# A change to a kernel

A Trainium2 kernel in raw Bass. Each change is traced through the code before it is run; then its result is given, and at the end why.

## The inputs

From the reference program:

~~~python
D_MODEL = 1024
BATCH = 1
SEQ = 256
DEPTH = 2
CTX_LEN = 256
GRID_W = 64
N_EVEN = (DEPTH + 1) // 2
N_ODD = DEPTH // 2
EPS = 1e-6
MLA_HEADS = 8
QK_NOPE = 64
QK_ROPE = 32
QK_HEAD = QK_NOPE + QK_ROPE
V_HEAD = 64
Q_LORA = 256
KV_LORA = 128
MLA_WIDTH = MLA_HEADS * V_HEAD
ROPE_BASE = 10000.0
ATTN_BLOCK = 128
S5_WIDTH = 512
S5_GROUP = 16
S5_GROUPS = S5_WIDTH // S5_GROUP
S5_STATE = 64
S5_MIN_STEP = 1e-3
S5_MAX_STEP = 1e-1
EVEN_IN = Q_LORA + KV_LORA + QK_ROPE + S5_WIDTH
EVEN_OUT = MLA_WIDTH + S5_WIDTH
HY_WIDTH = D_MODEL
FILT_EMB = 33
FILT_BANDS = (FILT_EMB - 1) // 2
FILT_HIDDEN = 64
SHORT_CONV = 3
HY_MIN_DECAY = -math.log(1e-2) / 1.5
HY_MAX_DECAY = -math.log(1e-2) / 0.3
N_EXPERTS = 64
TOP_K = 6
EXPERT_FF = 256
SHARED_FF = 256
ROUTE_SCALE = 2.5
MOE_BLOCK = 256
kernel_name = 'hybrid_mla_s5_hyena_moe_prefix_dit'
~~~

The reference program's inputs, by name, type and shape:

~~~text
x: float32 [1, 256, 1024]
c: float32 [1, 1024]
ctx: float32 [1, 256, 1024]
c_ctx: float32 [1024]
ada_w: float32 [2, 1024, 6144]
ada_b: float32 [2, 6144]
ev_w_in: float32 [1, 1024, 928]
mla_q_norm: float32 [1, 256]
mla_w_uq: float32 [1, 256, 768]
mla_kv_norm: float32 [1, 128]
mla_w_ukv: float32 [1, 128, 1024]
mla_q_qknorm: float32 [1, 96]
mla_k_qknorm: float32 [1, 96]
s5_lam_re: float32 [1, 2, 32, 64]
s5_lam_im: float32 [1, 2, 32, 64]
s5_log_step: float32 [1, 2, 32]
s5_b_re: float32 [1, 2, 32, 64, 16]
s5_b_im: float32 [1, 2, 32, 64, 16]
s5_c_re: float32 [1, 2, 32, 16, 64]
s5_c_im: float32 [1, 2, 32, 16, 64]
s5_d: float32 [1, 512]
s5_glu_w: float32 [1, 512, 512]
s5_glu_b: float32 [1, 512]
ev_w_out: float32 [1, 1024, 1024]
hy_w_in: float32 [1, 1024, 3072]
hy_conv_w: float32 [1, 3, 3072]
hy_conv_b: float32 [1, 3072]
hy_f_w1: float32 [1, 33, 64]
hy_f_b1: float32 [1, 64]
hy_f_w2: float32 [1, 64, 64]
hy_f_b2: float32 [1, 64]
hy_f_w3: float32 [1, 64, 2048]
hy_f_freq: float32 [1, 64]
hy_bias: float32 [1, 1024]
hy_w_out: float32 [1, 1024, 1024]
moe_router_w: float32 [2, 1024, 64]
moe_router_b: float32 [2, 64]
moe_w_gate: float32 [2, 64, 1024, 256]
moe_w_up: float32 [2, 64, 1024, 256]
moe_w_down: float32 [2, 64, 256, 1024]
moe_sh_gate: float32 [2, 1024, 256]
moe_sh_up: float32 [2, 1024, 256]
moe_sh_down: float32 [2, 256, 1024]
~~~

## The kernel

This version passes the check below. Parts that the changes do not touch are left out, as marked.

~~~python
import math
from contextlib import ExitStack
import numpy as np
import concourse.bass as bass
from concourse import mybir
F32 = mybir.dt.float32
U32 = mybir.dt.uint32
BF16 = mybir.dt.bfloat16
ALU = mybir.AluOpType
ACT = mybir.ActivationFunctionType
AX = mybir.AxisListType
P = 128
D = 1024
KD = D // P
L = 256
# ... lines 16 to 28 left out
NE, TOPK, FF = 64, 6, 256
ROUTE_SCALE = 2.5
HYW = 1024
FH, FE = 64, 33
# ... lines 33 to 43 stand in the diff
CTAB_STEPS = 24
DOWNS, SUMS = NG + 1, NG + 3
SPLIT = 3
SG = 4
NSETS = -(-NG // SG)
GU, HT, DN, ACC = 0, 1, 2, 4
# ... lines 50 to 52 left out
WEXP = KD * FF * 2 + (FF // P) * D
ADC = 512
NADC = 2 * 6 * D // ADC
# ... lines 56 to 69 left out
S5P, NS5P = offsets((("lre", NT5), ("lim", NT5), ("lst", NT5), ("br", NT5 * C5), ("bi", NT5 * C5),
                     ("cr", NT5 * C5), ("ci", NT5 * C5)))
CST, NCST = offsets((("ident", P), ("cos", L), ("sin", L), ("swap", QKH), ("eye16", C5), ("pick", 2 * HEADS - 1), ("fold", ROPE)))
# ... lines 73 to 86 stand in the diff
    def __call__(self, ins):
        self.n += 1
        ins.then_inc(self.own, 1)
        self.eng.wait_ge(self.own, self.n)
    def then(self, ins, name):
        self.counts[name] = self.counts.get(name, 0) + 1
        ins.then_inc(self.sem(name), 1)
        self.eng.wait_ge(self.sem(name), self.counts[name])
def program(nc, A):
    with ExitStack() as ctx:
        sems = {}
        def sem(name):
            if name not in sems:
                sems[name] = ctx.enter_context(nc.semaphore(name))
            return sems[name]
        NAR = 53200
        ar = ctx.enter_context(nc.sbuf_tensor("arena", [P, NAR], F32))
        ps = ctx.enter_context(nc.psum_tensor("ps", [P, 8, 512], F32))
# ... lines 105 to 130 left out
        hX = tiles(r_h, KD, L)
# ... lines 132 to 205 left out
        m2 = m1 + RING * WEXP
        wring = at(m1, RING * WEXP).rearrange("p (b n) -> p b n", b=RING)
# ... lines 208 to 216 left out
        sg, hh = at(m4 + L, FF), at(m4 + L + FF, FF)
        hT2 = tiles(m4 + L + 2 * FF, 2, P)
        r_mc = m4 + L + 2 * FF + 2 * P
# ... lines 220 to 222 left out
        selg = at(r_keep, 2 * SG * S).bitcast(BF16).rearrange("p (t g s) -> p t g s", t=2, g=SG)
        sel = at(r_sel, 4 * S).rearrange("p (b t s) -> p b t s", b=2, t=2)
        r_tab = r_sel + 4 * S
        pos = tiles(r_tab, 2, NE)
        rt = at(r_tab + 2 * NE, 4 * NE).rearrange("p (t e c) -> p t e c", t=2, c=2)
        wtab = at(r_tab + 6 * NE, NG)
# ... lines 229 to 232 left out
        order = at(r_tab + 8 * NE + 24, NE, 1).bitcast(U32)
        iota_last = at(r_tab + 9 * NE + 24, S)
        hot = [tiles(a, 2, P) for a in (r_sel, r_tab + 10 * NE + 24)]
        assert r_tab + 10 * NE + 24 + 2 * P <= rz
        def rt_at(i, n):
            base, first = (r_row, 0) if i < 16 else (r_keep + 8 * NE, 16) if i < 24 else (m2 + 2 * D, 24)
            return at(base + NE * (i - first), n)
# ... lines 240 to 242 left out
        NR = 4
        unsorted = rt_at(24, 2 * P).rearrange("p (k t) -> p k t", k=2)
        unsorted_t = rt_at(28, 2 * P).rearrange("p (k t) -> p k t", k=2)
        sorting = rt_at(32, P)
        loads, ahead = rt_at(34, NE), rt_at(35, NE)
        rank_at = rt_at(37, NE)
        own, rank, count, extent, crowded = (rt_at(0, NE)[:, i:i + 1] for i in range(5))
        oh_last = at(r_sel, L)
        rparts = rt_at(16, NE * NR).bitcast(BF16).rearrange("p (t e c) -> p t e c", t=2, c=NR)
        def mcst(name, i=0, n=None):
            a, w = MCST[name]
# ... lines 254 to 284 stand in the diff
            return ps[:, HT, a:a + 3 * NR * groups]
        def acc(k):
            return ps[:, ACC + k // 2, (k % 2) * L:(k % 2 + 1) * L]
        def most_tokens(li, eng):
            return eng.value_load(flags[:, li:li + 1], min_val=0, max_val=L + HALF)
# ... lines 290 to 317 left out
        HC = {"fc": h3 + 16384, "fs": h3 + 16640, "zemb": h3 + 17408, "ic": m2 + 4096, "is": m2 + 4608, "decay": m1}
# ... lines 319 to 332 left out
        def scol(li, j, k, m=0):
# ... lines 334 to 338 left out
        def near(i):
            return i - sum(j < i for j in FAR)
        def far_half(i, half):
            return tiles(FAR[i] + half * 4 * ADC, 4, ADC)
        def ada_chunk(pe, i):
            c, first, last_one = (i - FIRST, FIRST, LATER - 1) if i < LATER else (i - LATER, LATER + 1, NADC - 1)
# ... lines 345 to 351 left out
            if i in FAR:
                pe.wait_ge(sem("far_in"), 16 * (sum(j < i for j in FAR) + 1))
            for half in range(2):
                if i not in FAR:
                    pe.wait_ge(sem(f"ada_in{half}"), 16 * (near(i) - FIRST + 1))
                for k in range(4):
                    a = 2 * (GROUP - 1 - c)
                    w = far_half(i, half) if i in FAR else ada_half(i, half)
                    last = pe.matmul(ps[32 * k:32 * k + 2 * GROUP, 7, :], scz[:, 4 * half + k, a:a + 2 * GROUP], w[:, k],
                                     start=i == first and half == 0, stop=i == last_one and half == 1, skip_group_check=True)
# ... lines 362 to 393 left out
        def _(sp):
            def load(dst, src, name, n=16):
                sp.dma_start(dst, src).then_inc(sem(name), 16)
# ... lines 397 to 440 left out
            load(w_att[1], A["ev_w_out"][:, 1:4], "wout_in")
            ada_load(LATER - 1)
            sp.wait_ge(sem("pv_mm"), HEADS // 2)
# ... lines 444 to 452 stand in the diff
                load(at(r_mc, NMCST), A["mcst"], "rw_in")
            def moe_loads(li):
# ... lines 455 to 512 stand in the diff
                    load(hyw[:, 0], A["hy_w_in"][HYP[0]], "hyw_in0")
                sp.wait_ge(sem("dn_mm"), (li + 1) * DOWNS)
                sp.wait_ge(sem("hscr_out"), 16 * (li + 1))
                def more(s, i):
                    sp.wait_ge(sem(f"ov_d{li}"), i * OVD + OVD * NE * (s - 1) + 1)
                    e = sp.value_load(order[0:1, bass.ds(i, 1)], min_val=0, max_val=NE - 1)
# ... lines 519 to 525 stand in the diff
            sp.wait_ge(sem("att_mm"), 1)
            first_experts(0, (2,))
# ... lines 528 to 543 left out
            for name in ("ic", "is"):
# ... lines 545 to 557 left out
                ada_load((LATER + 4, LATER + 6, NADC - 1)[n - 3])
            sp.wait_ge(sem("hy_proj"), 4)
# ... lines 560 to 566 stand in the diff
            sp.wait_ge(sem("conv_mm"), KD)
            router_loads(1)
            sp.wait_ge(sem("conv_done"), 6)
            first_experts(1, (0,))
# ... lines 571 to 576 left out
        def _(pool):
# ... lines 578 to 587 left out
            ch.then(pool.tensor_copy(kh[NOPE:QKH], krl[NOPE:QKH].unsqueeze(1).broadcast_to([ROPE, HEADS, 2 * L])), "kr_copied")
# ... lines 589 to 600 left out
            a8, b8 = (v.unsqueeze(1).broadcast_to([P, XCH // 2, 2, NT5]) for v in (A8, B8))
# ... lines 602 to 604 left out
            for out in (est[:, 0:8], tree[:, 0:4], est[:, 0:2], st[:, 2:3]):
                n //= 2
                w1, w2 = wide[:, 0:n], wide[:, 8:8 + n]
                step(out, a.unsqueeze(1).broadcast_to([P, n, 2, NT5]), b.unsqueeze(1).broadcast_to([P, n, 2, NT5]),
# ... lines 609 to 619 left out
            def moe_pool(li):
# ... lines 621 to 625 left out
                pool.wait_ge(sem("tables_ready"), TABLES * (li + 1))
# ... lines 627 to 637 left out
        def _(pe):
            def mm(out, lhsT, rhs, start, stop, skip=False):
                return pe.matmul(out, lhsT, rhs, start=start, stop=stop, skip_group_check=skip)
            def idle_products(bank, n):
                for _ in range(n):
# ... lines 643 to 647 left out
            def token_norms(first, bank, use):
                for k in range(KD):
                    pe.wait_ge(sem("squared"), first + k + 1)
# ... lines 651 to 654 left out
            def spread_roots(bank, use):
                pe.wait_ge(sem("rr_ready"), use + 1)
                for t in range(2):
                    last = mm(ps[:, bank, L + t * P:L + (t + 1) * P], rr[:, t:t + 1].broadcast_to([P, P]), ident, True, True)
                last.then_inc(sem("norm_mm"), 1)
            def chunk_kernels(half):
# ... lines 661 to 666 left out
                for i in range(2):
                    for d in range(2):
                        j0 = 0 if d == 0 else 1
                        off = (2 * i + d) * TW
                        for b, tab in ((bdr, ctr), (bdi, ctn)):
# ... lines 672 to 857 left out
            def s5_outputs(p):
# ... lines 859 to 864 left out
                for d in range(2):
                    j0 = 1 - d
                    for r, tab in ((0, ctr), (1, ctn)):
                        for i in range(4):
                            for g in pair:
                                rows, gp = slice((g % 2) * N5, (g % 2 + 1) * N5), (8 * i + g) // 2
                                states = st[rows, 2:2 + XCH, r, 2 * gp] if d == 0 else stb[rows, :, r, gp]
                                last = mm(out_of(i, g), states, tab[rows, gp, d, j0:j0 + T5].rearrange("p j c -> p (j c)"), False, d == 1 and r == 1)
# ... lines 873 to 928 left out
            def moe_pe(li):
                def turn(out, in_, one, first):
                    return mm(out, in_, one, True, True) if first else pe.transpose(out, in_, one)
                def gate_up_of(n):
                    for k in range(KD):
                        if n == NG - 1 and k == KD // 2:
                            pe.wait_ge(sem("w_back"), 16 * 3 * (li + 1))
                        for c, rows in column_tiles(n):
                            last = mm(ps[rows, GU, :], xgT[n % 2][:, k, rows], gate_up(slot_of(c), k), k == 0, k == KD - 1)
# ... lines 938 to 940 left out
                def down_of(n, halves=range(2)):
                    for half in halves:
# ... lines 943 to 946 left out
                def pick_rows(n):
                    pe.wait_ge(sem("hot_ready"), li * NG + n + 1)
                    for k in range(KD):
                        for t in range(2):
                            last = mm(ps[:, DN + k // 4, (k % 4) * P:(k % 4 + 1) * P], rows_of[:, t, k * P:(k + 1) * P], hot[n % 2][:, t], t == 0, t == 1)
                    last.then_inc(sem("picked_mm"), 1)
                def to_tokens(n, ks):
                    for k in ks:
# ... lines 955 to 957 left out
                def last_to_tokens(ks):
                    for k in ks:
# ... lines 960 to 963 left out
                for k in range(KD):
                    pe.wait_ge(sem("hx_ready"), 2 * KD * li + k + 1)
                    last = mm(ps[NE * (k % 2):NE * (k % 2 + 1), 5, 0:L], rw[:, k], hX[:, k], k < 2, k >= KD - 2, skip=True)
                last.then_inc(sem("logits"), 1)
                def rows_turned(n):
                    t, c = n // 2, n % 2
                    for k in range(4):
                        last = pe.transpose(ps[:, n, k * P:(k + 1) * P], hX[:, 4 * c + k, t * P:(t + 1) * P], ident)
# ... lines 972 to 974 left out
                for t in range(2):
                    last = mm(ps[:, 5, L + t * NE:L + (t + 1) * NE], lt[:, t * P:(t + 1) * P], folded, True, True)
# ... lines 977 to 986 stand in the diff
                    for n in range(SG * q, min(SG * (q + 1), NG)):
                        c, m = columns_of(n)[0][0], len(columns_of(n))
                        for t in range(2):
                            last = mm(table_of(n)[:, 0:NR * m], selg[:, t, n % SG], rparts[:, t, c:c + m].rearrange("p e c -> p (e c)"), t == 0, t == 1, skip=True)
                    last.then_inc(sem("tab_mm"), 1)
                def shared_down(k):
                    for f in range(2):
                        last = mm(acc(k), w_down(SHARED, f, k // 4)[:, (k % 4) * P:(k % 4 + 1) * P], hTs[:, f], k == 0 and f == 0, False, skip=True)
                    return last
                shared_gate_up(0)
# ... lines 997 to 999 left out
                mm(ps[:, 0, 0:NE], mcst("tri"), m0, True, True)
                mm(ps[:, 0, NE:2 * NE], ones, m0, True, False)
                mm(ps[:, 0, NE:2 * NE], mcst("tri"), m1_, False, True)
                mm(ps[:, 0, 2 * NE:3 * NE], ones, m0, True, False)
                mm(ps[:, 0, 2 * NE:3 * NE], ones, m1_, False, True).then_inc(sem("route_mm"), 1)
                shared_gate_up(1, range(0, 4))
                pe.wait_ge(sem("route"), 4 * li + 2)
                for t in range(2):
                    last = pe.transpose(ps[:, 3, t * P:(t + 1) * P], unsorted[:, t], ident)
# ... lines 1009 to 1042 stand in the diff
                    if n >= 1:
                        pe.wait_ge(sem("h_done"), li * NG + n)
                    gate_up_of(n).then_inc(sem("gu_mm"), 1)
# ... lines 1046 to 1057 left out
                    if n < NSETS:
                        pe.wait_ge(sem("tables_ready"), TABLES * li + 2 + n)
# ... lines 1060 to 1070 left out
                    if t >= 0 and not whole(t):
                        pe.wait_ge(sem(f"w_dn{t % 2}"), 16 * down_loads(t, li))
                    if n == NG - 1:
                        down_of(n, (0,)).then_inc(sem("dn_mm"), 1)
                        down_of(n, (1,)).then_inc(sem("dn_mm"), 1)
                        break
                    down_of(n).then_inc(sem("dn_mm"), 1)
# ... lines 1078 to 1087 left out
                def more(s, i):
# ... lines 1089 to 1100 left out
                    for k in range(KD):
                        last = mm(ps[0:S, GU, :], xgT[0][:, k, 0:S], gate_up(0, k), k == 0, k == KD - 1)
# ... lines 1103 to 1123 left out
            def project(n, js=range(4)):
# ... lines 1125 to 1128 left out
                for m in range(js[0] * KD, (js[-1] + 1) * KD):
# ... lines 1130 to 1136 left out
                    last = mm(ps[:, 2 * (1 - n % 2) + j // 2, (j % 2) * L:(j % 2 + 1) * L], hyw[:, n % 3, k, j * P:(j + 1) * P], hX[:, k], k == 0 and j % 2 == 0, k == KD - 1, skip=True)
# ... lines 1138 to 1141 left out
            def halves(banks, mat, src, c, name):
# ... lines 1143 to 1235 left out
        def _(act):
# ... lines 1237 to 1370 left out
            def shifted(li, use, jsh):
                for k in range(KD):
                    act.wait_ge(sem("hx_scaled"), KD * use + k + 1)
                    f(hX[:, k], hX[:, k], ACT.Identity, bias=scol(li, jsh, k)).then_inc(sem("hx_ready"), 1)
            def moe_act(li):
# ... lines 1376 to 1389 left out
                act.wait_ge(sem("sh_gu"), 2 * li + 1)
                f(sgs, ps[:, 6, :], ACT.Silu).then_inc(sem("sh_sg"), 1)
                def picked_rows(n):
                    act.wait_ge(sem("picked_mm"), li * NG + n + 1)
                    f(xgT[n % 2][:, 0:4].rearrange("p k t -> p (k t)"), ps[:, DN, :], ACT.Copy).then_inc(sem("xt_act"), 1)
                picked_rows(0)
                for n in range(NG):
                    if n + 1 < NG and picked_ahead(n + 1):
                        picked_rows(n + 1)
                    act.wait_ge(sem("gu_mm"), li * NG + n + 1)
                    if n >= 1:
                        act.wait_ge(sem("h_done"), li * NG + n)
                    f(sg, ps[:, GU, 0:FF], ACT.Silu).then_inc(sem("sg_ready"), 1)
                    if n + 1 < NG and not picked_ahead(n + 1):
                        picked_rows(n + 1)
                    act.wait_ge(sem("dn_mm"), li * DOWNS + n + (1 if n < NG - 1 else 2))
# ... lines 1406 to 1412 left out
                def more(s, i):
                    act.wait_ge(sem(f"ov_p{li}"), i * OVP + OVP * NE * (s - 1) + 3)
                    f(sg[0:S], ps[0:S, GU, 0:FF], ACT.Silu).then_inc(sem(f"ov_a{li}"), 1)
# ... lines 1416 to 1466 left out
        def _(dve):
            ch = Chain(dve, sem("dve_chain"), sem)
            tt, ts, stt = dve.tensor_tensor, dve.tensor_scalar, dve.scalar_tensor_tensor
# ... lines 1470 to 1476 left out
            dve.tensor_reduce(cst("fold"), ident.rearrange("p (g m) -> p m g", m=ROPE), AX.X, ALU.add).then_inc(sem("cleared"), 1)
# ... lines 1478 to 1527 left out
            def normed(li, use, bank, jsh):
# ... lines 1529 to 1533 left out
                for k in range(KD):
                    stt(hX[:, k], xT[:, k], scol(li, jsh + 1, k), ps[:, bank, L:2 * L], M, M).then_inc(sem("hx_scaled"), 1)
            for k in range(KD):
                ts(hT[:, k, 0:L], hT[:, k, 0:L], scol(0, 1, k, 1), scol(0, 0, k, 1), M, AD).then_inc(sem("h_ctx"), 1)
# ... lines 1538 to 1575 left out
            def chunk_table(i):
                part, step = i // 6, i % 6
# ... lines 1578 to 1612 left out
            ch(tt(td, col("s5d", 0, GP, 32).rearrange("p (i q) -> p i q", q=4).unsqueeze(3).broadcast_to([32, 4, 4, C5]),
                  cst("eye16", 32).unsqueeze(1).unsqueeze(1).broadcast_to([32, 4, 4, C5]), M))
# ... lines 1615 to 1618 left out
            for half in range(2):
                dve.wait_ge(sem("kk_mm"), half + 1)
                src = ps[:, (0, 3)[half], :].rearrange("p (i d j c) -> p i d j c", d=2, j=T5, c=C5)
                gs = slice(2 * half, 2 * half + 2)
# ... lines 1623 to 1633 left out
            def rope(first, v):
                for b in range(4):
                    dve.wait_ge(sem("rot_mm"), first + b + 1)
                    ch.then(tt(turn_tmp[:, 2 * b:2 * b + 2], ps[0:QKH, turning[b], :].rearrange("p (h t) -> p h t", h=2),
                               cst("sin", QKH).unsqueeze(1).broadcast_to([QKH, 2, L]), M), "rope_done")
                ch(tt(v, v, cst("cos", QKH).unsqueeze(1).broadcast_to([QKH, HEADS, L]), M))
# ... lines 1640 to 1645 left out
            def pair_step(out, state, flipped, add, n):
                t1, t2 = wide[:, 0:n], out
                a, b = (v.unsqueeze(1).broadcast_to([P, n, 2, NT5]) for v in (A8, B8))
# ... lines 1649 to 1652 left out
            for n in range(2 * HEADS + 1):
                if n < 2 * HEADS:
                    dve.wait_ge(sem("scores_done"), n + 1)
                    ch(dve.tensor_reduce(at(r_st + 32, 1), ps[:, score_bank[n % 3], :], AX.X, ALU.max))
                    ch.then(ts(at(r_st + n, 1), at(r_st + 32, 1), -QKH ** -0.5, None, M), "max_done")
                if n >= 1:
# ... lines 1659 to 1661 left out
                    ch.then(ts(prob[:, k % 3], prob[:, k % 3], at(r_st + 33, 1), None, M), "prob_ready")
                if n in (2, 4):
                    half = slice((n - 2) * 4, (n - 2) * 4 + 8)
                    even, odd = est[:, XCH:NCH:2][:, half], est[:, XCH + 1:NCH:2][:, half]
                    flipped = est[:, XCH:NCH:2, ::-1][:, half]
                    a, b = (v.unsqueeze(1).broadcast_to([P, 8, 2, NT5]) for v in (A8, B8))
# ... lines 1668 to 1689 left out
            for li, j in ((0, 4), (1, 1)):
                ch(ts(mod[:, li, j], mod[:, li, j], 1.0, None, AD))
# ... lines 1692 to 1694 left out
            def moe_dve(li):
                normed(li, 2 * li, (4, 0)[li], 3)
# ... lines 1697 to 1705 stand in the diff
                dve.wait_ge(sem("rexp"), li + 1)
                ch(dve.memset(sorting, 0.0))
                def T(i, n=1):
                    return rt_at(i, NE * n)
                ch(ts(T(2, 2), T(2, 2), 1.0, None, AD))
# ... lines 1711 to 1713 left out
                def over_experts(v):
                    return v.unsqueeze(2).broadcast_to([P, 2, NE])
# ... lines 1716 to 1718 left out
                ch(tt(b_, s_, T(0).unsqueeze(1).broadcast_to([P, 2, NE]), AD))
# ... lines 1720 to 1722 left out
                ch(tt(eq, b_, over_experts(top[:, :, TOPK - 1]), ALU.is_equal))
                ch(dve.tensor_reduce(need, gt, AX.X, AD))
                ch(ts(need, need, -1.0, float(TOPK), M, AD))
# ... lines 1726 to 1730 left out
                ch(tt(w_, gt, s_, M))
                ch(dve.tensor_reduce(need, w_, AX.X, AD))
# ... lines 1733 to 1744 stand in the diff
                ch(dve.tensor_reduce(rank, ahead, AX.X, AD))
                for h in range(2):
# ... lines 1747 to 1770 stand in the diff
                          of_groups[:, :, :, 0].unsqueeze(3).broadcast_to([P, 2, n, S]), ALU.is_equal))
                    for t in range(2):
                        ins = tt(selg[:, t, g:g + n, S:].rearrange("p g (h s) -> p g h s", h=2), mcst("iota", 0, HALF).unsqueeze(1).unsqueeze(1).broadcast_to([P, n, 2, HALF]),
                                 of_groups[:, t, :, 1:3].unsqueeze(3).broadcast_to([P, n, 2, HALF]), ALU.is_equal)
                        ch(ins) if t == 0 else ch.then(ins, "sel_ready")
                def tables(q):
                    a, b = SG * q, min(SG * (q + 1), NG)
                    dve.wait_ge(sem("tab_mm"), NSETS * li + q + 1)
                    tab = table_of(a, b - a).rearrange("p (g c) -> p g c", c=3 * NR)
# ... lines 1780 to 1820 stand in the diff
                    ch(tt(small[:, t], small[:, t], shift[:, t], AD))
                def rest_of_rows(n):
                    dve.wait_ge(sem("y_act"), 2 * (li * NG + n) + 2)
                    tt(yb[:, 2], yr, yb[:, 1], SU).then_inc(sem("y_dve"), 1)
                for n in range(NG):
                    if n >= 1:
                        rest_of_rows(n - 1)
                    if n + 1 < NG and picked_ahead(n + 1):
                        picked_rows(n + 1)
                    if n >= 2:
                        dve.wait_ge(sem("sc_mm"), li * SUMS + n - 1)
                    ts(oh[:, n % 2] if n < NG - 1 else oh_last, mcst("iota", 0, L), tokf[:, n:n + 1], None, ALU.is_equal).then_inc(sem("oh_ready"), 1)
# ... lines 1833 to 1835 left out
                    stt(hh, sg, wtab[:, n:n + 1], ps[:, GU, FF:2 * FF], M, M).then_inc(sem("h_done"), 1)
                    if n + 1 < NG and not picked_ahead(n + 1):
                        picked_rows(n + 1)
                    if n + 2 < NG:
                        hot_columns(n + 2)
                    dve.wait_ge(sem("ht_mm"), li * NG + n + 1)
                    if n >= 1:
                        dve.wait_ge(sem("dn_mm"), li * DOWNS + n)
                    dve.tensor_copy(hT2.rearrange("p f t -> p (f t)"), ps[:, HT, 0:2 * P]).then_inc(sem("hT_ready"), 1)
                    if n == NG - 1:
                        dve.wait_ge(sem("dn_mm"), li * DOWNS + n + 1)
                        dve.tensor_copy(yr[:, 0:512], ps[:, DN, :]).then_inc(sem("y_dve"), 2)
                        break
                    dve.wait_ge(sem("dn_mm"), li * DOWNS + n + 1)
# ... lines 1850 to 1859 left out
                def more(s, i):
# ... lines 1861 to 1867 left out
                    oc(one_hot(sel[:, 0], iota_last if s == L // S else mcst("iota_more", (s - 1) * S, S), i))
                    oc(dve.tensor_copy(sel[:, 1, :, 0:2], rt[:, :, bass.ds(i, 1)].rearrange("p t e c -> p t (e c)")))
                    dve.wait_ge(ovp, i * OVP + OVP * base + 1)
                    found = ps[0:S, HT, 0:2]
                    oc(ts(ov[:, 1:2], found[:, 0:1], 0.0, mcst("beyond")[0:S], ALU.is_equal, M))
                    oc(tt(ov[:, 1:2], ov[:, 1:2], found[:, 0:1], AD))
                    oc(ts(ib[:, 0:1], ov[:, 1:2], -1.0, None, AD))
                    oc(dve.tensor_copy(ov[:, 0:1], found[:, 1:2]))
                    oc(ts(ov[:, 3:4], found[:, 0:1], -1.0, None, AD))
                    oc(dve.memset(ov[:, 2:3], 0.0))
                    oc(ts(ov_oh, mcst("iota", 0, L)[0:S], ov[:, 3:4], None, ALU.is_equal))
# ... lines 1879 to 1882 left out
                    oc(stt(hh[0:S], sg[0:S], ov[:, 0:1], ps[0:S, GU, FF:2 * FF], M, M))
# ... lines 1884 to 1894 left out
            def filter_argument(i):
# ... lines 1896 to 1899 left out
                ch(ts(a, ps[0:FH, 4 + i, 0:L], col("fb1" if i == 0 else "fb2", rows=FH), col("freq", rows=FH), AD, M))
                reduced(at(hsc, L, FH), a, t, 0)
                ch.then(ts(t, t, 0.0, None, M), "hid_arg")
# ... lines 1903 to 1914 left out
            def filter_ends(w):
                for c in range(2):
                    half = slice(c * 512, (c + 1) * 512)
# ... lines 1918 to 2016 left out
def columns(v):
# ... lines 2018 to 2041 left out
def hyena_constants():
# ... lines 2043 to 2048 left out
    C, S = np.cos(w).astype(np.float32), np.sin(w).astype(np.float32)
# ... lines 2050 to 2052 left out
    put("is", tiles_of(np.ascontiguousarray(S.T) / np.float32(L)))
# ... lines 2054 to 2127 left out
    A = {k[3:]: nc.dram_tensor(k, v.shape, mybir.dt.from_np(v.dtype), kind="ExternalInput").ap() for k, v in arrays.items()}
# ... lines 2129 to 2133 left out
~~~

## The check

Each version is built for the chip and then run in the instruction-level simulator with its race detector on. The run must end, and the outputs must be finite and agree with the reference within bounds. A version can fail by a data race, a semaphore race, a deadlock, NaN or inf, wrong values, a read of memory that it has not written, or a refusal by the build. The simulator fills memory that was never written with NaN and refuses most reads of bytes that still belong to an earlier tile.

## Change 1, to the kernel above

~~~diff
--- before.py
+++ after.py
@@ -33,11 +33,12 @@
 RING, FIRST_SLOT, SHARED = 6, 3, 2
 S, HALF = 64, 32
 STATIC = 4
-FIXED = STATIC + 1
-PAIRS = STATIC // 2
-NG = PAIRS + (NE - STATIC) // 3
-BIG = STATIC + NG - PAIRS
-TRIPLES = NG - PAIRS
+FIXED_COLUMNS = (0, 1, 2, 5)
+TRIPLES = (NE - 4) // 3
+NG = TRIPLES + 2
+LAST = TRIPLES
+MIDDLE = 12
+BIG = TRIPLES + 4
 LATE = 8
 FIRST, GROUP = 4, 12
 SECOND, FILL_AT, LATER = 9, 11, 16
@@ -73,14 +74,24 @@
 MCST, NMCST = offsets((("tri", P), ("iota", S), ("iota_more", L - S), ("tok", 2), ("row", 2), ("beyond", 1)))
 HCST, NHCST = offsets((("fc", 2 * L), ("fs", 2 * L), ("ic", 2 * L), ("is", 2 * L), ("decay", 2 * HYW), ("zemb", L)))
 def columns_of(n):
-    if n < PAIRS:
-        return [(2 * n, slice(0, S)), (2 * n + 1, slice(S, 2 * S))]
-    c = STATIC + 3 * (n - PAIRS)
+    if n in (0, MIDDLE):
+        c = 0 if n == 0 else NE - 2
+        return [(c, slice(0, S)), (c + 1, slice(S, 2 * S))]
+    c = 2 + 3 * (n - 1 - (n > MIDDLE))
     return [(c, slice(0, S)), (c + 1, slice(S, S + HALF)), (c + 2, slice(S + HALF, 2 * S))]
 def column_tiles(n):
     return [(c, slice(a, a + HALF)) for c, rows in columns_of(n) for a in range(rows.start, rows.stop, HALF)]
-def group_of(c):
-    return c // 2 if c < STATIC else PAIRS + (c - STATIC) // 3
+def slots_of(n):
+    if n in (0, MIDDLE):
+        return (FIRST_SLOT, FIRST_SLOT + 1) if n == 0 else (0, FIRST_SLOT)
+    if n < MIDDLE:
+        return (0, 3, 4) if n % 2 == 0 else (5, 1, SHARED)
+    return (0, 3, 1) if n % 2 == 0 else (4, 5, SHARED)
+SLOT, GROUP_OF, FREED_BY = {}, {}, {}
+for n in range(NG):
+    for slot, (c, _) in zip(slots_of(n), columns_of(n)):
+        FREED_BY[c] = max((GROUP_OF[b] for b in SLOT if SLOT[b] == slot), default=None)
+        SLOT[c], GROUP_OF[c] = slot, n
 class Chain:
     def __init__(self, eng, semaphore, sem):
         self.eng, self.own, self.sem, self.n, self.counts = eng, semaphore, sem, 0, {}
@@ -254,31 +265,34 @@
             return at(r_mc + a + i, w if n is None else n)
         def gate_up(slot, k):
             return wring[:, slot, k * 2 * FF:(k + 1) * 2 * FF]
+        def shared_quarter(c, k):
+            at_k = (c // 2) * KD * FF + k * FF + (c % 2) * P
+            return wring[:, SHARED, at_k:at_k + P]
         def w_down(slot, f, c):
             a = 2 * KD * FF + f * D + c * 512
             return wring[:, slot, a:a + 512]
         def down_aside(c):
-            return c % RING == SHARED + RING - FIRST_SLOT and c < 2 * RING
+            return c in (4, 4 + RING)
         def w_down_of(c, f, half):
             a = r_h + f * D + half * 512
             return at(a, 512) if down_aside(c) else w_down(slot_of(c), f, half)
-        def slot_of(e):
-            return (e + FIRST_SLOT) % RING
+        def slot_of(c):
+            return SLOT[c]
         def whole(t):
-            return LATE <= t < TRIPLES - 2
+            return LATE <= t < LAST
         def picked_ahead(n):
-            return LATE < n - PAIRS < TRIPLES - 1
+            return LATE < n - 1 < LAST
         def split_gate_up(c):
-            return RING <= c < STATIC + 9
+            return c == 4 or RING <= c < 14
         def down_loads(t, li):
             def loads(last):
-                return sum(0 if whole(i) else 2 if i == 0 else 3 for i in range(t % 2, last + 1, 2))
-            return li * loads(TRIPLES - 1) + loads(t)
+                return sum(0 if whole(i) else 2 if i < 2 else 3 for i in range(t % 2, last + 1, 2))
+            return li * loads(LAST - t % 2) + loads(t)
         def triple_loads(t, li):
             def loads(last):
                 return sum(2 if split_gate_up(c) else 1 for i in range(t % 2, last + 1, 2)
-                           for c in range(STATIC + 3 * i, STATIC + 3 * i + 3) if c >= FIXED)
-            return li * loads(TRIPLES - 1) + loads(t)
+                           for c, _ in columns_of(i + 1) if c not in FIXED_COLUMNS)
+            return li * loads(LAST - t % 2) + loads(t)
         TABLES = 1 + NSETS
         def table_of(n, groups=1):
             a = L + 3 * NR * (n % SG)
@@ -444,9 +458,14 @@
             sp.wait_ge(sem("wout_in"), 32)
             load(glu_w, A["glu_w"], "wout_in")
             load(w_s5, A["ev_w_out"][:, 4:], "wout_in")
+            def shared_load(li):
+                halves = A["w_shared"][li][:, 0:2 * KD * FF].rearrange("p (k h n) -> p h k n", k=KD, h=2)
+                for h in range(2):
+                    load(wring[:, SHARED, h * KD * FF:(h + 1) * KD * FF].rearrange("p (k n) -> p k n", n=FF), halves[:, h], "w_shared")
+                load(wring[:, SHARED, 2 * KD * FF:], A["w_shared"][li][:, 2 * KD * FF:], "w_shared")
             def first_experts(li, experts):
                 for e in experts:
-                    load(wring[:, slot_of(e)], A["w_experts"][li, e], f"w_pair{min(e // 2, 1)}")
+                    load(wring[:, slot_of(FIXED_COLUMNS[e])], A["w_experts"][li, e], f"w_pair{e // 2}")
             def router_loads(li):
                 load(rw, A["router_w"][li], "rw_in")
                 load(rt_at(0, NE), A["router_b"][li:li + 1].broadcast_to([P, NE]), "rw_in")
@@ -455,58 +474,53 @@
                 sp.wait_ge(sem("x_mixed"), KD * (li + 1))
                 if li == 0:
                     router_loads(0)
-                first_experts(li, (3, 4))
+                first_experts(li, (3,))
                 def expert_at(c):
                     return sp.value_load(order[0:1, c:c + 1], min_val=0, max_val=NE - 1)
                 GUW = 2 * KD * FF
                 FRONT = GUW // 2
                 def gate_up_part(columns, experts, t, front):
                     for c in columns:
-                        n = group_of(c - RING)
+                        n = FREED_BY[c]
                         if front and n < SPLIT:
                             sp.wait_ge(sem("gu_front"), li * SPLIT + n + 1)
                         else:
                             sp.wait_ge(sem("gu_mm"), li * NG + n + 1)
                         part = slice(0, FRONT) if front else slice(FRONT, GUW)
-                        name = "w_back" if t == TRIPLES - 1 and not front else f"w_gu{t % 2}"
+                        name = "w_back" if t == LAST and not front else f"w_gu{t % 2}"
                         load(wring[:, slot_of(c), part], A["w_experts"][li, experts[c]][:, part], name)
                 def half_loads(columns, experts, t, down):
                     part, name = (slice(GUW, WEXP), f"w_dn{t % 2}") if down else (slice(0, GUW), f"w_gu{t % 2}")
                     for c in columns:
-                        if c - RING >= 0:
-                            sp.wait_ge(sem("dn_mm" if down else "gu_mm"), li * (DOWNS if down else NG) + group_of(c - RING) + 1)
-                        else:
-                            sp.wait_ge(sem("sh_gu"), 2 * (li + 1))
-                        if down and down_aside(c - RING) and not down_aside(c):
+                        if FREED_BY[c] is not None:
+                            sp.wait_ge(sem("dn_mm" if down else "gu_mm"), li * (DOWNS if down else NG) + FREED_BY[c] + 1)
+                        if down and c == 4 + 2 * RING:
                             sp.wait_ge(sem("sh_down"), li + 1)
                         load(at(r_h, 2 * D) if down and down_aside(c) else wring[:, slot_of(c), part], A["w_experts"][li, experts[c]][:, part], name)
                 sp.wait_ge(sem("tables_ready"), TABLES * li + 1)
-                first = {c: expert_at(c) for c in range(FIXED, STATIC + 6)}
-                half_loads((5,), first, 0, False)
-                half_loads((5,), first, 0, True)
-                for front in (True, False):
-                    gate_up_part((6,), first, 0, front)
-                    gate_up_part((7,), first, 1, front)
-                half_loads((6,), first, 0, True)
-                half_loads((7,), first, 1, True)
-                gate_up_part((8, 9), first, 1, True)
-                gate_up_part((8, 9), first, 1, False)
-                half_loads((8, 9), first, 1, True)
-                for t in range(2, NG - PAIRS):
-                    triple = range(STATIC + 3 * t, STATIC + 3 * t + 3)
-                    experts = {c: expert_at(c) for c in triple}
-                    if t in (2, TRIPLES - 1):
-                        gate_up_part(triple, experts, t, True)
-                        gate_up_part(triple, experts, t, False)
-                        half_loads(triple, experts, t, True)
+                first = {3: expert_at(3)}
+                half_loads((3,), first, 0, False)
+                first[4] = expert_at(4)
+                half_loads((3,), first, 0, True)
+                for n, part in enumerate((slice(0, FRONT), slice(FRONT, GUW))):
+                    sp.wait_ge(sem("sh_gu"), 2 * li + n + 1)
+                    load(wring[:, SHARED, part], A["w_experts"][li, first[4]][:, part], "w_gu0")
+                half_loads((4,), first, 0, True)
+                for t in range(1, LAST + 1):
+                    columns = [c for c, _ in columns_of(t + 1) if c not in FIXED_COLUMNS]
+                    experts = {c: expert_at(c) for c in columns}
+                    if t in (1, 2, 3, LAST):
+                        gate_up_part(columns, experts, t, True)
+                        gate_up_part(columns, experts, t, False)
+                        half_loads(columns, experts, t, True)
                         continue
                     if whole(t):
-                        for c in triple:
-                            sp.wait_ge(sem("dn_mm"), li * DOWNS + group_of(c - RING) + 1)
+                        for c in columns:
+                            sp.wait_ge(sem("dn_mm"), li * DOWNS + FREED_BY[c] + 1)
                             load(wring[:, slot_of(c)], A["w_experts"][li, experts[c]], f"w_gu{t % 2}")
                         continue
-                    half_loads(triple, experts, t, False)
-                    half_loads(triple, experts, t, True)
+                    half_loads(columns, experts, t, False)
+                    half_loads(columns, experts, t, True)
                 if li == 0:
                     sp.wait_ge(sem("hscr_out"), 16)
                     sp.wait_ge(sem("dn_mm"), NG - 1)
@@ -519,7 +533,7 @@
                     sp.dma_start(wring[:, 0], A["w_experts"][li, e]).then_inc(sem(f"ov_w{li}"), 16)
                 overflow(sp, more, most_tokens(li, sp))
             sp.wait_ge(sem("y_mm"), 1)
-            load(wring[:, SHARED], A["w_shared"][0], "w_shared")
+            shared_load(0)
             first_experts(0, (0,))
             sp.wait_ge(sem("ada_mm"), LATER)
             first_experts(0, (1,))
@@ -560,7 +574,7 @@
             sp.wait_ge(sem("hf_ready"), 8)
             load(hyo, A["hy_w_out"], "hyo_in")
             sp.wait_ge(sem("hy_proj"), 6)
-            load(wring[:, SHARED], A["w_shared"][1], "w_shared")
+            shared_load(1)
             sp.wait_ge(sem("filter_mm"), 14 + 1)
             sp.wait_ge(sem("Y_ready"), 2)
             first_experts(1, (1, 2))
@@ -977,10 +991,10 @@
                 last.then_inc(sem("logits"), 1)
                 for n in range(1, 4):
                     rows_turned(n)
-                pe.wait_ge(sem("w_shared"), 16 * (li + 1))
+                pe.wait_ge(sem("w_shared"), 48 * (li + 1))
                 def shared_gate_up(c, ks=range(KD)):
                     for k in ks:
-                        last = mm(ps[:, 6 + c // 2, (c % 2) * L:(c % 2 + 1) * L], gate_up(SHARED, k)[:, c * P:(c + 1) * P], hX[:, k], k == 0, k == KD - 1)
+                        last = mm(ps[:, 6 + c // 2, (c % 2) * L:(c % 2 + 1) * L], shared_quarter(c, k), hX[:, k], k == 0, k == KD - 1)
                     return last
                 def find_tokens(q):
                     pe.wait_ge(sem("sel_ready"), li * NSETS + q + 1)
@@ -1009,34 +1023,35 @@
                 last.then_inc(sem("hrow_mm"), 1)
                 shared_gate_up(1, range(4, KD)).then_inc(sem("sh_gu"), 1)
                 pe.wait_ge(sem("route"), 4 * li + 3)
-                mm(ps[0:1, 2, 2 * P:2 * P + NE], mcst("tok", 0, 1), sorting[:, 0:NE], True, True)
+                mm(ps[0:1, GU, 0:NE], mcst("tok", 0, 1), sorting[:, 0:NE], True, True).then_inc(sem("route_mm"), 1)
                 pe.wait_ge(sem("route_copied"), 6 * (li + 1))
                 for t in range(2):
                     last = mm(ps[:, 2, t * P:(t + 1) * P], unsorted_t[:, t], sorting, True, True)
                 last.then_inc(sem("route_mm"), 1)
+                shared_gate_up(2)
                 pe.wait_ge(sem("route"), 4 * (li + 1))
                 mm(ps[0:1, 0, 3 * NE:4 * NE], extent, ident[:, 0:NE], True, True).then_inc(sem("route_mm"), 1)
-                shared_gate_up(2)
                 pick_rows(0)
+                shared_gate_up(3, range(0, 4))
+                shared_gate_up(3, range(4, KD)).then_inc(sem("sh_gu"), 1)
                 find_tokens(0)
-                shared_gate_up(3).then_inc(sem("sh_gu"), 1)
                 def filler(n, ks):
                     return to_tokens(n - 1, ks)
                 def shared_part(n, last):
-                    ks = ((0,), (1,)) if n == 0 else ((2, 3), (4,)) if n == 3 else ((5, 6), (7,)) if n == 4 else ((), ())
+                    ks = ((0,), (1,)) if n == 0 else ((2, 3), (4,)) if n == 2 else ((5, 6), (7,)) if n == 3 else ((), ())
                     for k in ks[last]:
                         ins = shared_down(k)
                         if k == KD - 1:
                             ins.then_inc(sem("sh_down"), 1)
                 for n in range(NG):
-                    t = n - PAIRS
+                    t = n - 1
                     if n + 1 < NG and picked_ahead(n + 1):
                         pe.wait_ge(sem("y_act"), 2 * (li * NG + n) - 1)
                         pe.wait_ge(sem("y_dve"), 2 * (li * NG + n) - 1)
                         pick_rows(n + 1)
-                    if t < 0:
-                        pe.wait_ge(sem(f"w_pair{n}"), 16 * (2, 3)[n] * (li + 1))
-                    else:
+                    if n < 2:
+                        pe.wait_ge(sem(f"w_pair{n}"), 16 * 2 * (li + 1))
+                    if n >= 1:
                         pe.wait_ge(sem(f"w_gu{t % 2}"), 16 * triple_loads(t, li))
                     pe.wait_ge(sem("xt_act"), li * NG + n + 1)
                     pe.wait_ge(sem("xt_dve"), li * NG + n + 1)
@@ -1697,9 +1712,10 @@
                 dve.wait_ge(sem("rw_in"), 48 * (li + 1))
                 ch(dve.tensor_copy(rt[:, :, :, 0], mcst("tok").unsqueeze(2).broadcast_to([P, 2, NE])))
                 ch(dve.tensor_copy(rparts[:, :, :, 0], mcst("tok").unsqueeze(2).broadcast_to([P, 2, NE])))
-                ch(dve.tensor_copy(rank_at[:, 0:STATIC], mcst("iota", 0, STATIC)))
-                placed = rank_at[:, STATIC:].rearrange("p (g m) -> p g m", m=3)
-                ch(dve.tensor_copy(placed[:, :, 0], mcst("iota", STATIC, BIG - STATIC)))
+                ch(dve.tensor_copy(rank_at[:, 0:2], mcst("iota", 0, 2)))
+                ch(dve.tensor_copy(rank_at[:, NE - 2:], mcst("iota", BIG - 2, 2)))
+                placed = rank_at[:, 2:NE - 2].rearrange("p (g m) -> p g m", m=3)
+                ch(dve.tensor_copy(placed[:, :, 0], mcst("iota", 2, TRIPLES)))
                 for m in range(2):
                     ch(dve.tensor_copy(placed[:, :, 1 + m], mcst("iota", BIG, NE - BIG).rearrange("p (g m) -> p g m", m=2)[:, :, m]))
                 ch(ts(iota_last, mcst("iota_more", 2 * S, S), float(S), None, AD))
@@ -1733,12 +1749,12 @@
                 ch(dve.reciprocal(need, need))
                 ch(ts(need, need, ROUTE_SCALE, None, M))
                 ch(tt(unsorted[:, :, NE:], w_, over_experts(need), M))
-                dve.wait_ge(sem("route_mm"), 3 * li + 1)
+                dve.wait_ge(sem("route_mm"), 4 * li + 1)
                 ch(stt(unsorted[:, :, 0:NE], ps[:, 0, 0:2 * NE].rearrange("p (t e) -> p t e", t=2), 1.0, gt, AD, M))
                 ch.then(ts(unsorted[:, :, 0:NE], unsorted[:, :, 0:NE], -1.0, None, AD), "route")
                 counts = ps[:, 0, 2 * NE:3 * NE]
                 ch(stt(loads, counts, float(NE), mcst("iota"), M, SU))
-                ch(ts(loads[:, 0:FIXED], mcst("iota", 0, FIXED), -1.0, 1e6, M, AD))
+                ch(ts(loads[:, 0:STATIC], mcst("iota", 0, STATIC), -1.0, 1e6, M, AD))
                 ch(tt(ahead, loads, folded, M))
                 ch(dve.tensor_reduce(own, ahead, AX.X, AD))
                 ch(ts(ahead, loads, own, None, ALU.is_gt))
@@ -1747,24 +1763,38 @@
                     rows = slice(h * NE, (h + 1) * NE)
                     ins = ts(sorting[rows, h * NE:(h + 1) * NE], rank_at[rows], rank[rows], None, ALU.is_equal)
                     ch(ins) if h == 0 else ch.then(ins, "route")
+                def hot_columns(n):
+                    if n in (0, MIDDLE):
+                        slots = unsorted[:, :, 0:2] if n == 0 else pos[:, :, NE - 2:]
+                        tt(hot[n % 2].rearrange("p t (h s) -> p t h s", h=2), mcst("iota").unsqueeze(1).unsqueeze(1).broadcast_to([P, 2, 2, S]),
+                           slots.unsqueeze(3).broadcast_to([P, 2, 2, S]), ALU.is_equal).then_inc(sem("hot_ready"), 1)
+                        return
+                    c = columns_of(n)[0][0]
+                    ch(tt(hot[n % 2][:, :, 0:S], mcst("iota").unsqueeze(1).broadcast_to([P, 2, S]), pos[:, :, c:c + 1].broadcast_to([P, 2, S]), ALU.is_equal))
+                    tt(hot[n % 2][:, :, S:].rearrange("p t (h s) -> p t h s", h=2), mcst("iota", 0, HALF).unsqueeze(1).unsqueeze(1).broadcast_to([P, 2, 2, HALF]),
+                       pos[:, :, c + 1:c + 3].unsqueeze(3).broadcast_to([P, 2, 2, HALF]), ALU.is_equal).then_inc(sem("hot_ready"), 1)
+                hot_columns(0)
+                dve.wait_ge(sem("route_mm"), 4 * li + 2)
+                ch.then(ts(order, ps[0:1, GU, 0:NE], -1.0, None, AD), "tables_ready")
+                dve.wait_ge(sem("route_mm"), 4 * li + 3)
+                by_rank = ps[:, 2, 0:2 * P].rearrange("p (t n) -> p t n", t=2)
+                ch(dve.tensor_copy(pos, by_rank[:, :, 0:NE]))
+                ch(dve.tensor_copy(rt[:, :, :, 1], by_rank[:, :, NE:]))
                 ch(tt(ahead, counts, folded, M))
                 ch(dve.tensor_reduce(count, ahead, AX.X, AD))
                 ch(ts(extent, rank, float(BIG), float(HALF), ALU.is_ge, M))
                 ch(ts(crowded, count, float(HALF), None, ALU.is_gt))
                 ch(tt(extent, extent, crowded, M))
                 ch.then(tt(extent, extent, count, AD), "route")
-                dve.wait_ge(sem("route_mm"), 3 * li + 2)
-                ch.then(ts(order, ps[0:1, 2, 2 * P:2 * P + NE], -1.0, None, AD), "tables_ready")
-                by_rank = ps[:, 2, 0:2 * P].rearrange("p (t n) -> p t n", t=2)
-                ch(dve.tensor_copy(pos, by_rank[:, :, 0:NE]))
-                ch(dve.tensor_copy(rt[:, :, :, 1], by_rank[:, :, NE:]))
                 def one_hot(out, slots, e):
                     return tt(out, slots.unsqueeze(1).broadcast_to([P, 2, S]), pos[:, :, bass.ds(e, 1)].broadcast_to([P, 2, S]), ALU.is_equal)
                 def one_hots(q):
-                    a, b = max(SG * q, PAIRS), min(SG * (q + 1), NG)
-                    if q == 0:
-                        ch(tt(selg[:, :, 0:PAIRS].rearrange("p t g (h s) -> p t (g h) s", h=2), mcst("iota").unsqueeze(1).unsqueeze(1).broadcast_to([P, 2, STATIC, S]),
-                              pos[:, :, 0:STATIC].unsqueeze(3).broadcast_to([P, 2, STATIC, S]), ALU.is_equal))
+                    a, b = SG * q, min(SG * (q + 1), NG)
+                    if a in (0, MIDDLE):
+                        c, g = columns_of(a)[0][0], a % SG
+                        ch(tt(selg[:, :, g].rearrange("p t (h s) -> p t h s", h=2), mcst("iota").unsqueeze(1).unsqueeze(1).broadcast_to([P, 2, 2, S]),
+                              pos[:, :, c:c + 2].unsqueeze(3).broadcast_to([P, 2, 2, S]), ALU.is_equal))
+                        a += 1
                     c, n, g = columns_of(a)[0][0], b - a, a % SG
                     of_groups = pos[:, :, c:c + 3 * n].rearrange("p t (g m) -> p t g m", m=3)
                     ch(tt(selg[:, :, g:g + n, 0:S], mcst("iota").unsqueeze(1).unsqueeze(1).broadcast_to([P, 2, n, S]),
@@ -1780,41 +1810,32 @@
                     ch(ts(tokf[:, a:b], tab[:, :, 0], -1.0, None, AD))
                     ch(dve.tensor_reduce(wtab[0:S, a:b], tab[0:S, :, 1:NR], AX.X, AD))
                     ch(dve.tensor_reduce(wtab[S:S + HALF, a:b], tab[S:S + HALF, :, NR + 1:2 * NR], AX.X, AD))
-                    if a < PAIRS:
-                        ch(dve.tensor_reduce(wtab[S + HALF:, a:PAIRS], tab[S + HALF:, 0:PAIRS - a, NR + 1:2 * NR], AX.X, AD))
-                    t = max(a, PAIRS)
+                    t = a
+                    if a in (0, MIDDLE):
+                        ch(dve.tensor_reduce(wtab[S + HALF:, a:a + 1], tab[S + HALF:, 0:1, NR + 1:2 * NR], AX.X, AD))
+                        t = a + 1
                     ch.then(dve.tensor_reduce(wtab[S + HALF:, t:b], tab[S + HALF:, t - a:, 2 * NR + 1:3 * NR], AX.X, AD), "tables_ready")
-                def hot_columns(n):
-                    c = columns_of(n)[0][0]
-                    if n < PAIRS:
-                        tt(hot[n % 2].rearrange("p t (h s) -> p t h s", h=2), mcst("iota").unsqueeze(1).unsqueeze(1).broadcast_to([P, 2, 2, S]),
-                           pos[:, :, c:c + 2].unsqueeze(3).broadcast_to([P, 2, 2, S]), ALU.is_equal).then_inc(sem("hot_ready"), 1)
-                        return
-                    ch(tt(hot[n % 2][:, :, 0:S], mcst("iota").unsqueeze(1).broadcast_to([P, 2, S]), pos[:, :, c:c + 1].broadcast_to([P, 2, S]), ALU.is_equal))
-                    tt(hot[n % 2][:, :, S:].rearrange("p t (h s) -> p t h s", h=2), mcst("iota", 0, HALF).unsqueeze(1).unsqueeze(1).broadcast_to([P, 2, 2, HALF]),
-                       pos[:, :, c + 1:c + 3].unsqueeze(3).broadcast_to([P, 2, 2, HALF]), ALU.is_equal).then_inc(sem("hot_ready"), 1)
                 def picked_rows(n):
                     dve.wait_ge(sem("picked_mm"), li * NG + n + 1)
                     dve.tensor_copy(xgT[n % 2][:, 4:8].rearrange("p k t -> p (k t)"), ps[:, DN + 1, :]).then_inc(sem("xt_dve"), 1)
-                hot_columns(0)
                 rest = T(21, 2).rearrange("p (t e) -> p t e", t=2)
                 ch(dve.tensor_copy(rparts[:, :, :, 1], rt[:, :, :, 1]))
                 ch(tt(rest, rt[:, :, :, 1], rparts[:, :, :, 1], SU))
                 ch(dve.tensor_copy(rparts[:, :, :, 2], rest))
                 ch(tt(rest, rest, rparts[:, :, :, 2], SU))
                 ch(dve.tensor_copy(rparts[:, :, :, 3], rest))
-                dve.wait_ge(sem("route_mm"), 3 * (li + 1))
+                picked_rows(0)
+                dve.wait_ge(sem("route_mm"), 4 * (li + 1))
                 ch(dve.tensor_reduce(need[0:1, 0:1], ps[0:1, 0, 3 * NE:4 * NE], AX.X, ALU.max))
                 ch(dve.tensor_copy(flags[:, li:li + 1], need[0:1, 0:1]))
                 one_hots(0)
                 hot_columns(1)
-                picked_rows(0)
                 tables(0)
                 one_hots(1)
                 dve.wait_ge(sem("sh_gu"), 2 * li + 2)
                 dve.wait_ge(sem("sh_sg"), li + 1)
                 tt(hTs.rearrange("p f t -> p (f t)"), sgs, ps[:, 7, :], M).then_inc(sem("sh_hidden"), 1)
-                small = pos[:, :, STATIC:].rearrange("p t (g m) -> p t g m", m=3)[:, :, :, 1:3]
+                small = pos[:, :, 2:NE - 2].rearrange("p t (g m) -> p t g m", m=3)[:, :, :, 1:3]
                 shift = rt_at(2, 4 * (NE - BIG) // 2).rearrange("p (t g m) -> p t g m", t=2, m=2)
                 for t in range(2):
                     ch(ts(shift[:, t], small[:, t], float(HALF), float(HALF), ALU.is_ge, M))
~~~

### Trace

Step 1. The hunks in order.
- Constants: FIXED, PAIRS and group_of go. FIXED_COLUMNS, MIDDLE=12 and LAST arrive.
- Columns: the body of columns_of changes, and slots_of, SLOT, GROUP_OF and FREED_BY set the weight slots.
- Counts: shared_quarter, down_aside, slot_of, whole, picked_ahead, split_gate_up, down_loads and triple_loads (semaphores w_gu0/1, w_dn0/1).
- SP: shared_load makes three DMAs on w_shared. first_experts, w_pair and the streaming loop change.
- PE: the shared products use the new layout, the order row moves to bank GU, route_mm counts 4 per layer, and t=n-1.
- DVE: rank_at, hot_columns(0) from `unsorted`, one_hots, tables, `small`, and an earlier picked_rows(0).

Step 2. Constants. TRIPLES=20, NG=22, LAST=20, BIG=24, NSETS=6, so NG and BIG keep their values. Columns: n=0 gives 0,1; n=1 gives 2..4; n=11 gives 32..34; n=12 gives 62,63; n=13 gives 35..37; n=21 gives 59..61. All 64 are covered once.

Step 3. Are the ranks a permutation? Columns 0,1 take ranks 0,1. The 20 leading columns 2,5,... take 2..21, columns 62,63 take 22,23, and the 40 others take 24..63. Experts 0..3 get loads of 1e6 minus their index, so they have ranks 0..3 and sit in columns 0,1,2,5, which is FIXED_COLUMNS. This closes.

Step 4. Slots. c0→3, c1→4; c2→5, c3→1, c4→2; c5→0, c6→3, c7→4; c8→5, c9→1, c10→2. Near the middle: n=10 holds slots 0,3,4; n=11 holds 5,1,2; n=12 holds 0,3; n=13 holds 4,5,2; n=14 holds 0,3,1. FREED_BY is 10 for c62 and c63, 10 for c35 (slot 4), 11 for c36, c37 and c40, and 12 for c38 and c39. No weight is overwritten before its last reader: group 12 does not use slot 4, so group 10 is its last user.

Step 5. Shared layout. The source `(k h n)` has h=c//2, and shared_quarter reads (c//2)*2048 + k*256 + (c%2)*128. That agrees. Chunks 0,1 occupy 0:2048, which is FRONT. c4's front waits sh_gu 2li+1 (after chunk 1) and its back waits 2li+2 (after chunk 3). PE waits w_shared 48*(li+1), the full count of three DMAs.

Step 6. c4's down half goes to r_h, where hX also lives (2048 columns). SP issues it after sh_gu 2li+2, when chunk 3, the last shared gate/up product reading hX, has completed. c10 reuses it after dn_mm covers group 1. c16 returns to the ring after sh_down, raised at n=3. These are ordered.

Step 7. Load counts. t=0: c3 once plus c4 twice makes 3 on w_gu0, and split_gate_up(4) counts 2. t=1: c6, c7 in halves make 4 on w_gu1. t=2,3: six each. t=11 is whole with two loads, and columns_of(12) counts two. t=20: three on w_gu0 and three on w_back. down_loads: 2, 2, then 3 each for t=2..7, none for 8..19, then 3. No total is short, so no deadlock comes from a count. w_pair0 and w_pair1 get two loads each, and PE waits 32*(li+1).

Step 8. Routing on PE and DVE. route_mm 4li+1 is the counts, +2 the order row, +3 the sorted positions, +4 extent. The order row overwrites ps[0:1,0,0:64] after `route` 4li+3, so after DVE's read of 0:2*NE. start=True clears bits, not data, so counts at 128:192 survive. DVE reads bank 0 after route_mm 4li+2; PE's next bank 0 write waits `route` 4(li+1), which follows DVE's read of counts. pick_rows(0) writes banks 2 and 3 behind the same wait, which also follows the by_rank copy. ACT's lines on bank 0 are left out.

Step 9. hot_columns(0) reads unsorted[:, :, 0:2], positions of experts 0,1, already chained and equal to pos columns 0,1. one_hots(3) treats group 12 as a pair, then a=13, c=35, n=3. tables(3) takes wtab rows 96.. of group 12 from its second column. `small` is 2x20x2, and shift is 80 elements. These shapes agree.

Step 10. Can two batches on one w_gu semaphore be in flight at one wait? For t+2 (group t+3), the load must come after PE has passed the wait for t, at group t+1, or after batch t has landed in full. With FREED_BY equal to t+1 the dn_mm wait proves that. t=2 waits on group 1, t=3 on group 2, t=11 on group 10. But t=12 begins with c35, and FREED_BY[35] is 10, whereas t=10 is awaited at n=11.

Step 11. Follow that in layer 0. SP at t=10 issues c32, c33, c34 on w_gu0 once dn_mm>=10. At t=11 it issues c62, c63 on w_gu1 once dn_mm>=11. At t=12 its line `sp.wait_ge(sem("dn_mm"), li * DOWNS + FREED_BY[c] + 1)` again asks for 11 for c35, already met, and the load goes to `f"w_gu{t % 2}"`, w_gu0. dn_mm=11 comes at the end of PE's iteration 10. Only afterwards does iteration 11 perform `pe.wait_ge(sem(f"w_gu{t % 2}"), 16 * triple_loads(t, li))` with t=10.

Counting w_gu0 through t=10: 3 (t=0), 6 (t=2), 3 each for 4, 6, 8, 10, in all 21 loads, target 336. Before c32..34 it stands at 288. c35 can add up to 16 while c34 is not whole, so 336 can be reached by a mixture of the four transfers.

Step 12. Does one issuing engine close this? The Trainium skill's DMA page says completion is not FIFO per issuing engine, and that two DMAs in flight on one semaphore can satisfy a wait before the earlier has landed. Queue order is therefore no defence. The value loads of `order` depend on nothing at n=11 either. PE would read slots 5, 1, 2 perhaps before the data is there.

Step 13. Other places with the same shape: c40 has FREED_BY 11, but c38 and c39 precede it on SP and wait for group 12, so it is protected. c36 follows c35 and waits for group 11. At t=20, c59..61 wait for group 19, past the t=18 wait. Only c35 is exposed, in both layers.

Step 14. Weighing. Values, counts, slot reuse and PSUM order hold as far as printed. The unordered w_gu0 increment from c35 against the wait for t=10 exists structurally in each layer, whatever the timing. The linked read of slot 2 (c34) is a possible data race, but the ambiguous wait comes first. The forecast is that the detector reports a semaphore race on w_gu0 around group 11.

Verdict before the run: it fails with a semaphore race (chance of passing: 14 in 100).

### Result

The version failed with a semaphore race.

~~~text
SemaphoreRace: PE (I-5800) waits for semaphore $132 w_gu0 >= 336, which can be met by SP (I-804) (incremented it to 304), SP (I-810) (incremented it to 320), SP (I-816) (incremented it to 336) and also by SP (I-810) (incremented it to 320), SP (I-816) (incremented it to 336), SP (I-879) (incremented it to 352): on hardware the wait may pass after either.
~~~

## Trying a fix

Steps 10 to 13 found this fault. PE's wait for 336 on w_gu0 is t=10's, at group 11; SP I-804, I-810 and I-816 are c32 to c34, and I-879, incrementing to 352, is c35. Since FREED_BY[35] is 10, the load needs a floor at group t-1, also when its slot is free earlier.

~~~diff
--- before.py
+++ after.py
@@ -517,5 +517,5 @@
                     if whole(t):
                         for c in columns:
-                            sp.wait_ge(sem("dn_mm"), li * DOWNS + FREED_BY[c] + 1)
+                            sp.wait_ge(sem("dn_mm"), li * DOWNS + max(FREED_BY[c], t - 1) + 1)
                             load(wring[:, slot_of(c)], A["w_experts"][li, experts[c]], f"w_gu{t % 2}")
                         continue
~~~

For c35 the wait becomes dn_mm >= li * DOWNS + 12. PE raises that after group 11, past its wait for t=10, so the c35 increment is ordered behind the wait in both layers. Group 11 needs only loads issued earlier, so no deadlock arises. Other whole batches keep their thresholds, except c40, which already follows c39. No count or address changes. The main risk is a second race hidden by the first, perhaps in left-out routing lines. Chance of passing: 77 in 100.

The patched version passed the check.

The run confirms that the w_gu0 race is gone and that no second fault shows. The patched version was not run on a chip. The patch cures the fault: in each layer c35's load now waits for group 11. It gives up that load's overlap with group 11. The changed threshold of c40 adds no order, since c39 before it already waits for group 12. The printed code shows no other place to mend.

## Why change 1 failed

A DMA that a wait does not count must be ordered after that wait, or after the increments that the wait counts, if it raises the same semaphore: by the Trainium skill's DMA page, completion is not FIFO per issuing engine. c32, c33 and c34 may be in flight together, since the wait for 336 counts all three; c35 is not counted and was ordered after neither. A chip could start group 11 on weights that have not landed (not run). Before the change, `group_of(c - RING)` made the first load of triple t wait for the very group that had awaited triple t-2.

The trace in hindsight. The verdict was right. Steps 10 and 11 decided it: FREED_BY of c35 is 10, while t=10 is awaited in iteration 11.

Step 10 is false in "the dn_mm wait proves that" for the early batches and for t=20. Gate/up loads of t=2 and t=3 wait for gu_front or gu_mm, those of t=4 to 7 and t=20 for gu_mm; only the whole loads, t=8 to 19, wait for dn_mm. The order still holds there if gu_front follows the group's w_gu wait; its increment is left out.

The message settles that SP's issue order does not protect w_gu0. The patched version keeps the slot, count and routing changes of steps 2 to 9 as they were, so they raised no fault in the simulator. ACT's bank 0 lines in step 8 were left out.

To carry over. When buffer slots are reassigned and DMA batches alternate between two semaphores, check for the first load of each batch that it is ordered after the consumer's wait for the previous batch on that semaphore, or after that batch has landed in full. A slot that is free earlier than the usual distance can remove that order, notably where one group uses fewer slots.
